# A change to a kernel

A Trainium2 kernel in raw Bass for eight cores. Each change is traced through the code before it is run; then its result is given, and at the end why.

## The inputs

From the reference program:

~~~python
D_MODEL = 1024
BATCH = 8
SEQ = 2048
DEPTH = 2
HEAD_DIM = 64
A_HEADS = 4
DILATED_PATTERNS = ((128, 1), (512, 4), (2048, 16))
WIN_BLOCK = 64
B_HEADS = 8
MLA_Q_LORA = 384
MLA_KV_LORA = 256
MLA_NOPE = 64
MLA_ROPE = 32
MLA_V = 64
ROPE_THETA = 10000.0
C_HEADS = 4
DIFF_QK = 32
DIFF_V = 64
D_FF = 2816
QUERY_BLOCK = 128
EPS = 1e-6
NEG_INF = -1e30
A_COLS = 3 * A_HEADS * HEAD_DIM
B_COLS = MLA_Q_LORA + MLA_KV_LORA + MLA_ROPE
C_COLS = 2 * (C_HEADS * 2 * DIFF_QK) + C_HEADS * DIFF_V
N_IN = A_COLS + B_COLS + C_COLS
D_MIX = A_HEADS * HEAD_DIM + B_HEADS * MLA_V + C_HEADS * DIFF_V
def setup_inputs(seed: int = 0) -> dict:
    key = jax.random.key(seed)
    ks = iter(jax.random.split(key, 32))
    f32 = jnp.float32
    def dense(shape, fan_in):
        return jax.random.normal(next(ks), shape, f32) * (fan_in ** -0.5)
    def gain(shape):
        return 1.0 + 0.02 * jax.random.normal(next(ks), shape, f32)
    return {
        "x": jax.random.normal(next(ks), (BATCH, SEQ, D_MODEL), f32),
        "positions": jnp.broadcast_to(jnp.arange(SEQ, dtype=jnp.int32), (BATCH, SEQ)),
        "ffn1_norm": gain((DEPTH, D_MODEL)),
        "ffn1_w_gate": dense((DEPTH, D_MODEL, D_FF), D_MODEL),
        "ffn1_w_up": dense((DEPTH, D_MODEL, D_FF), D_MODEL),
        "ffn1_w_down": dense((DEPTH, D_FF, D_MODEL), D_FF),
        "mix_norm": gain((DEPTH, D_MODEL)),
        "w_in": dense((DEPTH, D_MODEL, N_IN), D_MODEL),
        "mla_q_norm": gain((DEPTH, MLA_Q_LORA)),
        "mla_w_uq": dense((DEPTH, MLA_Q_LORA, B_HEADS * (MLA_NOPE + MLA_ROPE)), MLA_Q_LORA),
        "mla_kv_norm": gain((DEPTH, MLA_KV_LORA)),
        "mla_w_ukv": dense((DEPTH, MLA_KV_LORA, B_HEADS * (MLA_NOPE + MLA_V)), MLA_KV_LORA),
        "diff_lambda_q1": 0.1 * jax.random.normal(next(ks), (DEPTH, DIFF_QK), f32),
        "diff_lambda_k1": 0.1 * jax.random.normal(next(ks), (DEPTH, DIFF_QK), f32),
        "diff_lambda_q2": 0.1 * jax.random.normal(next(ks), (DEPTH, DIFF_QK), f32),
        "diff_lambda_k2": 0.1 * jax.random.normal(next(ks), (DEPTH, DIFF_QK), f32),
        "diff_head_norm": gain((DEPTH, DIFF_V)),
        "w_out": dense((DEPTH, D_MIX, D_MODEL), D_MIX),
        "ffn2_norm": gain((DEPTH, D_MODEL)),
        "ffn2_w_gate": dense((DEPTH, D_MODEL, D_FF), D_MODEL),
        "ffn2_w_up": dense((DEPTH, D_MODEL, D_FF), D_MODEL),
        "ffn2_w_down": dense((DEPTH, D_FF, D_MODEL), D_FF),
        "final_norm": gain((D_MODEL,)),
    }
~~~

## The kernel

This version passes the check below. Parts that the changes do not touch are left out, as marked.

~~~python
import math
import collections
import contextlib
import numpy as np
import ml_dtypes
import concourse.bass as bass
import concourse.mybir as mybir
from concourse.bass_utils import run_bass_kernel_spmd
F32 = mybir.dt.float32
BF16 = mybir.dt.bfloat16
F16 = mybir.dt.float16
I32 = mybir.dt.int32
AF = mybir.ActivationFunctionType
ALU = mybir.AluOpType
S = 2048
D = 1024
# ... lines 17 to 20 left out
TWO_PI = 2.0 * math.pi
# ... lines 22 to 36 stand in the diff
    rc[:, 0] = inv[pp % 16]
    rc[:, 1] = np.where((pp >= 96) & (pp % 32 < 16), -1.0, 1.0)
    rc[:, 2] = np.where(pp < 96, 0.5 * math.pi, 0.0)
    rc[:, 3] = EPS
    slopes = [2.0 ** (-(2 * h + 1)) for h in range(4)] + [2.0 ** (-(2 * h + 2)) for h in range(4)]
# ... lines 42 to 48 stand in the diff
    "mla_q_norm": [DEPTH, 384], "mla_w_uq": [DEPTH, 384, 768], "mla_kv_norm": [DEPTH, 256],
# ... lines 50 to 71 left out
        self.slot, self.freed = collections.defaultdict(int), set()
    def up(self, name, key, by=1):
        c = self.count[name] = self.count.get(name, 0) + by
        if self.dry:
            assert (name, key) not in self.mark, (name, key)
            self.mark[(name, key)] = c
        assert self.mark[(name, key)] == c, (name, key)
        return self.sem.get(name), by
    def free(self, s, key):
        assert self.dry or self.slot[key] == s
        self.freed.add(key)
        return self.sem.get("free%d" % s), 1
    def dma(self, name, key):
        return self.up(name, key, 16)
    def at(self, name, key):
        return 1 if self.dry else self.mark[(name, key)]
# ... lines 88 to 94 left out
        self.e, self.T, self.seen = e, T, {}
    def wait_ge(self, name, value):
        if value > self.seen.get(name, 0):
            if not self.T.dry:
                self.e.wait_ge(self.T.sem[name], value)
            self.seen[name] = value
class Slots:
    def __init__(self, T):
        self.T, self.i, self.prev, self.n = T, 0, {}, [0] * 4
    def take(self, key, s=None):
# ... lines 105 to 107 left out
        before = self.prev.get(s)
        self.prev[s] = key
        self.T.slot[key] = s
# ... lines 111 to 115 left out
def layout(arena_ap, ps, dr, out):
    t = L()
    t.dr, t.out, t.ps = dr, out, ps
    t.SL = [ps[:, i * 1024:(i + 1) * 1024] for i in range(4)]
    A = Arena(arena_ap, ARENA_WORDS)
    t.xT = A.alloc(8 * S * 4, F32).rearrange("p (c t) -> p c t", c=8)
    t.cst = A.alloc(384 * 4, F32)
    t.ones = A.alloc(128 * 2, BF16)
    t.ident = A.alloc(128 * 4, F32)
# ... lines 125 to 135 left out
    t.posk = t.cst[:, t.col["posk"]:t.col["posk"] + 16]
    t.den = [t.cst[:, t.col["den"] + 8 * i:t.col["den"] + 8 * i + 8] for i in range(2)]
# ... lines 138 to 143 left out
    t.diagA = z(140, 512 * 2, F16)
# ... lines 145 to 147 left out
    t.tmp0 = z(24, S * 4, F32)
    t.pqf = [z(o, 1024 * 4, F32) for o in (116, 136)]
# ... lines 150 to 155 stand in the diff
    t.wd = [z(88 + 3 * i, 12 * 128 * 2, BF16).rearrange("p (c f) -> p c f", c=12) for i in range(3)]
# ... lines 157 to 163 stand in the diff
    t.ckvn = z(76, 2 * S * 2, BF16).rearrange("p (c t) -> p c t", c=2)
# ... lines 165 to 168 left out
    t.accB = z(108, 1024 * 4, F32)
    t.bcB = z(112, 1024 * 4, F32)
    t.wukv = z(116, 2 * 1024 * 2, BF16).rearrange("p (c f) -> p c f", c=2)
    t.wqc = t.wst[1].rearrange("p (c h e) -> p c h e", c=3, h=8)
# ... lines 173 to 178 stand in the diff
    t.dist = z(0, 16 * 512 * 2, F16).rearrange("p (k q) -> p k q", k=16)
    t.PT += [z(28 + 2 * i, 1024 * 2, BF16) for i in range(2)]
    t.acc = [z(16 + 4 * i, 1024 * 4, F32) for i in range(2)]
    t.bc = z(24, 1024 * 4, F32)
# ... lines 183 to 188 left out
    t.yb = [z(4 + 4 * i, D * 4, F32) for i in range(4)]
# ... lines 190 to 220 stand in the diff
    _, qc, u = AC_SEQ[AC_END[g]][:3]
# ... lines 222 to 240 left out
def sp_program(e, t, T):
# ... lines 242 to 258 left out
    for l in range(DEPTH):
        for name, key, n in (("g1_", "ffn1_norm", 8), ("gm_", "mix_norm", 8), ("g2_", "ffn2_norm", 8),
                             ("gq_", "mla_q_norm", 3), ("gkv_", "mla_kv_norm", 2)):
# ... lines 262 to 266 left out
        for half in range(2):
            e.dma_start(out=t.cst[64 * half:64 * half + 64, gd:gd + 1], in_=g64,
                        allow_slow_non_contiguous=True).then_inc(*T.dma("cst", ("gdh", l, half)))
        for name, key in (("lq1_", "diff_lambda_q1"), ("lk1_", "diff_lambda_k1"),
                          ("lq2_", "diff_lambda_q2"), ("lk2_", "diff_lambda_k2")):
# ... lines 272 to 288 stand in the diff
        e.dma_start(out=t.dr["i_den"][g % 2].rearrange("(p i) -> p i", i=8), in_=t.den[g % 2]).then_inc(*T.dma("drt", key))
# ... lines 290 to 318 stand in the diff
                                in_=row[hh * 512:(hh + 1) * 512].partition_broadcast(64)).then_inc(
                                    *T.dma("bc", key if hh else (key, 0)))
# ... lines 321 to 327 stand in the diff
        key = ("u", 43, 1, th)
        w.wait_ge("full%d" % T.slot[key], T.at("full%d" % T.slot[key], key))
    e.dma_start(out=t.gfin, in_=t.dr["final_norm"].partition_broadcast(128)).then_inc(*T.dma("gfin", 0))
# ... lines 331 to 336 left out
def pool_program(e, t, T):
    w = Waits(e, T)
    np_, nd = 0, 0
    def full(key):
        return "full%d" % T.slot[key], T.at("full%d" % T.slot[key], key)
    def piece(l, i, c0, n):
# ... lines 343 to 345 left out
# ... lines 346 to 362 stand in the diff
        return full({0: ("cq", l, 1, 2), 1: ("ckv", l, 1, 1), 2: ("kpe", l, 1), 4: ("pj", l, "ak", 0, 1),
                     5: ("av", l, 3), 6: ("pj", l, "ck", 0, 1)}[i])
    for kind, l, which in STAGES:
        if kind == "ffn":
            f = 2 * l + which - 1
            pre = "ffn%d_" % which
            for g, (f0, nfc) in enumerate(GROUPS):
                for p in range(nfc // 2):
                    b = np_ % 2
                    if which == 2 and np_ % 11 == 0:
# ... lines 373 to 379 stand in the diff
                    e.dma_start(out=t.wgu[b][:, 0], in_=t.dr[pre + "w_gate"][l][:, fa:fa + 256].rearrange(
                        "(c p) f -> p c f", p=128)).then_inc(*T.dma("wgu%d" % b, ("g", np_)))
# ... lines 382 to 388 stand in the diff
                    if nd >= 3:
                        w.wait_ge(*full(("d", (nd - 3) // 16, (nd - 3) // 8 % 2, (nd - 3) % 8, 1)))
                    e.dma_start(out=t.wd[b][:, 0:nfc, :],
                                in_=t.dr[pre + "w_down"][l][f0 * 128:(f0 + nfc) * 128, dc * 128:(dc + 1) * 128].rearrange(
                                    "(c p) f -> p c f", p=128)).then_inc(*T.dma("wd%d" % b, nd))
# ... lines 394 to 396 left out
# ... lines 397 to 403 stand in the diff
        v = t.wst[0][:, 0:8 * 128].rearrange("p (c f) -> p c f", c=8)
        for i, (a, c0, n) in enumerate(((0, 1344, 96), (96, 1424, 16), (112, 1408, 16))):
            e.dma_start(out=v[:, :, a:a + n], in_=t.dr["w_in"][l][:, c0:c0 + n].rearrange("(c p) f -> p c f", p=128)).then_inc(
# ... lines 407 to 409 left out
        for c in range(3):
            for i, (a, c0, n) in enumerate(((0, 0, 96), (96, 80, 16), (112, 64, 16))):
                e.dma_start(out=t.wqc[:, c, :, a:a + n], in_=uq4[:, c, :, c0:c0 + n],
                            allow_slow_non_contiguous=True).then_inc(*T.dma("wst1", (l, 3) if (c, i) == (2, 2) else (l, 3, c, i)))
        piece(l, 4, 0, 384)
# ... lines 415 to 422 stand in the diff
                *T.dma("wout", l if c == 7 else (l, c)))
def pe_program(e, t, T):
    w = Waits(e, T)
    R = Slots(T)
    st = {"np": 0, "nd": 0, "s": 0}
    def slot(key, s=None):
        s, before = R.take(key, s)
        if before is not None:
            w.wait_ge("free%d" % s, T.at("free%d" % s, before))
        return s
    def freed(key):
        s = T.slot[key]
        w.wait_ge("free%d" % s, T.at("free%d" % s, key))
# ... lines 436 to 534 left out
    def prep(l, h, u):
# ... lines 536 to 545 left out
# ... lines 546 to 552 stand in the diff
                kt = (u - 8) * 8 + kk
# ... lines 554 to 560 left out
        for key in (("cq", l, 1, 2), ("ckv", l, 1, 1)):
# ... lines 562 to 593 left out
        for i, kind in ((4, "a"), (6, "c")):
# ... lines 595 to 613 left out
    def group_a(l):
        for kind in ("a", "c"):
            for nm in ("q", "k"):
                for p in range(2):
                    for th in range(2):
                        freed(("pj", l, kind + nm, p, th))
            for k4 in range(4):
# ... lines 621 to 651 stand in the diff
        def scores(i, s, start):
            _, qc, u, kt = AC_SEQ[i][:4]
# ... lines 654 to 659 left out
        for i in range(C0, AC_N + 4, 2):
# ... lines 661 to 678 left out
            for mp in range(2):
                for j in behind:
                    _, qc, u, kt, g, first, last = AC_SEQ[j]
# ... lines 682 to 686 left out
                    if first and mp == 1:
# ... lines 688 to 694 stand in the diff
        m = 3 * l + 2
        w.wait_ge("wout", T.at("wout", l))
        w.wait_ge("mixed", T.at("mixed", (l, 1, 1)))
# ... lines 698 to 722 left out
    for kind, l, which in STAGES:
# ... lines 724 to 739 left out
def act_program(e, t, T):
    w = Waits(e, T)
    st = {"np": 0, "k": 0}
    c_eps = cs(t, "rc", 1, 3)
    def full(key):
        s = T.slot[key]
        return s, "full%d" % s, T.at("full%d" % s, key)
    def freed(key):
        s = T.slot[key]
        w.wait_ge("free%d" % s, T.at("free%d" % s, key))
# ... lines 750 to 767 left out
        key = ("n", m, th)
# ... lines 769 to 837 left out
        for kind, scl, q, k, v_ in (("a", 0.125, t.qA, t.kA, t.vA), ("c", 32.0 ** -0.5, t.qC, t.kC, t.vC)):
# ... lines 839 to 855 left out
        key = ("nss", l, qc, p)
# ... lines 857 to 860 left out
        e.activation(t.rsn, t.rsn, AF.Exp, scale=-0.5).then_inc(*T.up("nrs", (l, qc, p)))
    def group_ac(l):
        for i in range(AC_N):
            key = ("sc", l, i)
            s, nm, v = full(key)
            if on_dve(i):
# ... lines 867 to 875 stand in the diff
# ... lines 876 to 891 left out
    for kind, l, which in STAGES:
# ... lines 893 to 906 left out
        e.activation(t.junk, t.SL[s], AF.Square, accum_out=sq_).then_inc(*T.up("ysq", tt))
        w.wait_ge("ysq", T.at("ysq", tt))
        e.activation(sq_, sq_, AF.Sqrt, bias=c_eps, scale=1.0 / D).then_inc(*T.up("yrt", tt))
def dve_program(e, t, T):
    w = Waits(e, T)
    st = {"np": 0, "k": 0}
    def full(key):
        s = T.slot[key]
        w.wait_ge("full%d" % s, T.at("full%d" % s, key))
        return s
    def freed(key):
        s = T.slot[key]
        w.wait_ge("free%d" % s, T.at("free%d" % s, key))
    def tables():
        r = slice(64, 128)
        tab, tmp, pi_ = t.tab0[r, :], t.tmp0[r, :], t.posi0[r, :]
        rc = [t.cst[r, t.col["rc"] + i:t.col["rc"] + i + 1] for i in range(3)]
# ... lines 924 to 940 left out
        e.tensor_tensor(tab, tab, tmp, ALU.add).then_inc(*T.up("tab", 5))
        w.wait_ge("tab", T.at("tab", 5))
# ... lines 943 to 955 stand in the diff
        w.wait_ge("sin", T.at("sin", 0))
        e.tensor_scalar(t.tab0[64:128, :], t.tab0[64:128, :], t.cst[64:128, t.col["rc"] + 1:t.col["rc"] + 2], None,
# ... lines 958 to 963 stand in the diff
            for a, b, nm in (("lq1_", "lk1_", "t1_"), ("lq2_", "lk2_", "t2_")):
                if last:
                    w.wait_ge("lam", T.at("lam", last))
# ... lines 967 to 970 left out
                last = (nm, l)
# ... lines 972 to 988 left out
    def ffn(l, which):
        f = 2 * l + which - 1
        m = 3 * l + (0 if which == 1 else 2)
        for g, (f0, nfc) in enumerate(GROUPS):
            for p in range(nfc // 2):
# ... lines 994 to 1000 left out
                for j, th in unit_order(first):
# ... lines 1002 to 1010 left out
# ... lines 1011 to 1017 stand in the diff
# ... lines 1018 to 1030 left out
        for nm, nchunk, dst in (("cq", 3, t.cqn), ("ckv", 2, t.ckvn)):
# ... lines 1032 to 1040 left out
        ra, rb = t.tab[0:32, 0:1024], t.tab[0:32, 1024:2048]
# ... lines 1042 to 1052 left out
    def evict(l, h, u):
# ... lines 1054 to 1075 left out
        else:
            k0 = (u - 8) * 8
            c0 = h % 2 * 64
            e.tensor_copy(t.vB[h % 2][:, k0:k0 + 8, c0:c0 + 64], o.rearrange("p (k e) -> p k e", k=8)).then_inc(*done)
# ... lines 1080 to 1085 stand in the diff
            ins = e.memset(t.vB[i][:, :, 64 - 64 * i:128 - 64 * i], 1.0)
# ... lines 1087 to 1089 left out
        for i in range(256 + 14):
# ... lines 1091 to 1101 left out
            if i >= 18 and i % 16 == 12:
                g = i // 16 - 1
                h, qh = g // 2, g % 2
                nr = slice(h % 2 * 64, h % 2 * 64 + 64)
                key = ("acc", "b", l, g)
                w.wait_ge("bc", T.at("bc", key))
                e.tensor_tensor(t.mixed[nr, 2 + h // 2, qh * 1024:(qh + 1) * 1024], t.accB[nr, :], t.bcB[nr, :],
                                ALU.mult).then_inc(*T.up("fin", key))
    def ones_v(kind, l, v):
# ... lines 1111 to 1126 stand in the diff
        nr = slice(g % 2 * 64, g % 2 * 64 + 64)
        a, bc = t.acc[g % 2][nr, :], t.bc[nr, :]
# ... lines 1129 to 1138 left out
            e.tensor_tensor(t.oC[nr, :], a[:, 0:512], a[:, 512:1024], ALU.add).then_inc(*T.up("osum", (l, g)))
# ... lines 1140 to 1142 left out
    def head_norm(l, qc, p):
        w.wait_ge("nrs", T.at("nrs", (l, qc, p)))
        e.scalar_tensor_tensor(t.mixed[:, 6 + p, qc * 512:(qc + 1) * 512], t.oC, cs(t, "gc_%d" % l), t.rsn,
                               ALU.mult, ALU.mult).then_inc(*T.up("mixed", (l, qc, p)))
# ... lines 1147 to 1157 stand in the diff
        else:
            ins.then_inc(*T.free(3, key))
    def group_ac(l):
# ... lines 1161 to 1175 stand in the diff
                w.wait_ge("dld%d" % (kt // 4), T.at("dld%d" % (kt // 4), (l, kind, qc)))
                v = t.SL[s].rearrange("p (m q) -> p m q", m=2)
# ... lines 1178 to 1189 stand in the diff
            for step in range(3):
# ... lines 1191 to 1213 left out
    for hh in range(2):
        ins = e.memset(t.blk[hh * 64:hh * 64 + 64, hh * 64:hh * 64 + 64], 1.0)
# ... lines 1216 to 1221 left out
    for kind, l, which in STAGES:
# ... lines 1223 to 1246 left out
def build():
    nc = bass.Bass("TRN2", target_bir_lowering=False)
    dr = {"x": nc.dram_tensor("x", [S, D], F32, kind="ExternalInput").ap(),
          "positions": nc.dram_tensor("positions", [S], I32, kind="ExternalInput").ap()}
# ... lines 1251 to 1261 stand in the diff
        arena = es.enter_context(nc.sbuf_tensor("arena", [128, ARENA_WORDS], F32))
        ps = es.enter_context(nc.psum_tensor("ps", [128, 4096], F32))
        t = layout(arena, ps, dr, out)
        T = Tally()
        for _ in range(2):
# ... lines 1267 to 1271 left out
        T.slot = dict(T.slot)
        T.dry, T.count = False, {}
        for name in names:
            T.sem[name] = es.enter_context(nc.semaphore("s_" + name))
        with nc.Block() as block:
# ... lines 1277 to 1280 left out
            def _(e):
                act_program(e, t, T)
            @block.vector
            def _(e):
                dve_program(e, t, T)
            @block.gpsimd
            def _(e):
                pool_program(e, t, T)
            @block.sync
            def _(e):
# ... lines 1291 to 1297 stand in the diff
    pos = np.asarray(inputs["positions"]).astype(np.int32)
    in_maps = []
    for b in range(8):
        m = dict(shared)
# ... lines 1302 to 1308 stand in the diff
    res = run_bass_kernel_spmd(nc, in_maps, core_ids=list(range(8)))
    return np.stack([np.asarray(r["out"], dtype=np.float32) for r in res.results], axis=0)
~~~

## The check

Each version is built for the chip and then run in the instruction-level simulator with its race detector on. The run must end, and the outputs must be finite and agree with the reference within bounds. A version can fail by a data race, a semaphore race, a deadlock, NaN or inf, wrong values, a read of memory that it has not written, or a refusal by the build. The simulator fills memory that was never written with NaN and refuses most reads of bytes that still belong to an earlier tile.

## Change 1, to the kernel above

~~~diff
--- before.py
+++ after.py
@@ -22,15 +22,19 @@
 GROUPS = ((0, 12), (12, 10))
 LAG = 3
 CB = 1440
+BAND = (((1, 0, 512, 0),), ((2, 0, 512, 0),), ((0, 0, 384, 0), (-2, 0, 128, 384)),
+        ((3, 128, 512, 128), (5, 384, 512, 0)), ((-1, 0, 256, 0), (4, 256, 512, 256)))
 def _host_consts():
     ident = np.eye(128, dtype=np.float32)
-    p = np.arange(128)[:, None]
-    j = np.arange(4096)[None, :]
-    dl = p - (j - 1920)
-    c = (np.abs(dl) <= 64).astype(np.float32)
-    c += ((dl % 4 == 0) & (np.abs(dl) <= 256)).astype(np.float32)
-    c += ((dl % 16 == 0) & (np.abs(dl) <= 1024)).astype(np.float32)
-    cmask = c.astype(ml_dtypes.bfloat16)
+    k = np.arange(128)[:, None]
+    band = np.zeros((128, 5, 512), dtype=np.float32)
+    for i, parts in enumerate(BAND):
+        for j, q0, q1, o0 in parts:
+            dl = 128 * j + k - np.arange(q0, q1)[None, :]
+            c = (np.abs(dl) <= 64).astype(np.float32) + ((dl % 4 == 0) & (np.abs(dl) <= 256))
+            band[:, i, o0:o0 + q1 - q0] = c
+    band = band.reshape(128, 2560).astype(ml_dtypes.bfloat16)
+    res = (np.abs(k - np.arange(128)[None, :]) <= 64).astype(ml_dtypes.bfloat16)
     inv = (np.float32(10000.0) ** (-np.arange(16, dtype=np.float32) / np.float32(16))).astype(np.float32)
     rc = np.zeros((128, 16), dtype=np.float32)
     pp = np.arange(128)
@@ -42,7 +46,7 @@
     diag = np.zeros((128, 8, 128), dtype=np.float16)
     for h, s in enumerate(slopes):
         diag[pp, h, pp] = -1024.0 * s
-    return ident, cmask, rc, diag.reshape(128, 1024)
+    return ident, band, res, rc, diag.reshape(128, 1024)
 PARAM_SHAPES = {
     "ffn1_norm": [DEPTH, D], "ffn1_w_gate": [DEPTH, D, DFF], "ffn1_w_up": [DEPTH, D, DFF],
     "ffn1_w_down": [DEPTH, DFF, D], "mix_norm": [DEPTH, D], "w_in": [DEPTH, D, NIN],
@@ -150,6 +154,8 @@
     t.ddif = z(97, 512 * 2, F16)
     t.dout = [z(98 + i, 512 * 2, F16) for i in range(2)]
     t.poski = z(141.375, 16 * 4, I32)
+    t.posri = z(141.4375, 16 * 4, I32)
+    t.posr = z(141.4375, 16 * 4, F32)
     t.lam = z(141.25, 32 * 4, F32)
     t.aT = z(32, 12 * S * 2, BF16).rearrange("p (c t) -> p c t", c=12)
     t.wgu = [z(o, 2 * 8 * 256 * 2, BF16).rearrange("p (g c f) -> p g c f", g=2, c=8) for o in (80, 128)]
@@ -157,7 +163,6 @@
     t.sg = [z(108 + 4 * i, 1024 * 4, F32) for i in range(2)]
     t.tab = z(32, S * 4, F32)
     t.mixed = z(32, 8 * S * 2, BF16).rearrange("p (c t) -> p c t", c=8)
-    t.cmask = z(56, 4096 * 2, BF16)
     t.wst = [z(128 + 6 * i, 8 * 384 * 2, BF16) for i in range(2)]
     t.PT = [z(120 + 2 * i, 1024 * 2, BF16) for i in range(4)]
     t.cqn = z(64, 3 * S * 2, BF16).rearrange("p (c t) -> p c t", c=3)
@@ -173,6 +178,17 @@
     t.qA = [z(64 + 4 * i, S * 2, BF16) for i in range(2)]
     t.kA = [z(72 + 4 * i, S * 2, BF16) for i in range(2)]
     t.vA = z(80, 16 * 384 * 2, BF16).rearrange("p (k r e) -> p k r e", k=16, r=2)
+    t.vR = [z(o, 16 * 192 * 2, BF16).rearrange("p (r e) -> p r e", r=16) for o in (32, 56)]
+    t.dres = z(0, 4 * 512 * 2, F16)
+    t.dband = [z(o, 5 * 512 * 2, F16).rearrange("p (k q) -> p k q", k=5) for o in (4, 9)]
+    t.bmask = [z(o, 512 * 2, BF16) for o in (28, 29, 30, 31, 138)]
+    t.rmask = z(26.25, 128 * 2, BF16)
+    t.resV = [[z(o, 512 * 4, F32) for o in (128, 130, 132, 134)], [z(o, 512 * 4, F32) for o in (38, 136, 62, 14)]]
+    t.resV0 = z(128, S * 4, F32)
+    t.rden = z(16, S * 4, F32)
+    t.den16 = z(26, 64 * 4, F32).rearrange("p (a q e) -> p a q e", a=2, q=4)
+    t.sA = [z(16 + 2 * i, 512 * 4, F32) for i in range(3)]
+    t.dstage = z(22, 512 * 4, F32)
     t.qC = [z(92 + 4 * i, S * 2, BF16) for i in range(2)]
     t.kC = [z(100 + 4 * i, S * 2, BF16) for i in range(2)]
     t.vC = z(108, 16 * 384 * 2, BF16).rearrange("p (k r e) -> p k r e", k=16, r=2)
@@ -190,31 +206,28 @@
     t.junk = z(20, D * 4, F32)
     t.ssq = z(24, 16 * 4, F32)
     return t
-_MASK = np.asarray(_host_consts()[1]).astype(np.float32)
 def b_steps():
     return [(h, qh, kt) for h in range(8) for qh in range(2) for kt in range(16)]
+def band_parts(qc, k):
+    return [(4 * qc + j, q0, q1, o0) for j, q0, q1, o0 in BAND[k] if 0 <= 4 * qc + j < 16]
 def ac_steps():
-    seq, g = [], 0
-    for kind, n in (("a", 2), ("c", 4)):
+    seq, g = [("r", p, s4) for p in range(2) for s4 in range(4)], 0
+    for kind, n, m in (("t", 2, 5), ("c", 4, 16)):
         for qc in range(4):
-            kts = list(range(16))
-            if kind == "a":
-                kts = [kt for kt in kts if _MASK[:, qc * 512 - 128 * kt + 1920:][:, 0:512].any()]
             for u in range(n):
-                seq += [(kind, qc, u, kt, g, kt == kts[0], kt == kts[-1]) for kt in kts]
+                seq += [(kind, qc, u, k, g, k == 0, k == m - 1) for k in range(m)]
                 g += 1
     return seq
 B_SEQ, AC_SEQ = b_steps(), ac_steps()
-AC_END = {x[4]: i for i, x in enumerate(AC_SEQ) if x[6]}
+AC_END = {x[4]: i for i, x in enumerate(AC_SEQ) if len(x) > 3 and x[6]}
 ENDS = {i: g for g, i in AC_END.items()}
 AC_N = len(AC_SEQ)
 UNIT_AT = {4: 0, 6: 1, 9: 2, 11: 3, 13: 4, 20: 5, 22: 6, 25: 7, 27: 8, 29: 9}
-def dist_loads(kind, qc):
-    first = min(i for i, x in enumerate(AC_SEQ) if x[:2] == (kind, qc))
-    need = sorted({x[3] // 4 for x in AC_SEQ if x[:2] == (kind, qc)})
-    return [(j, max([i for i in range(first) if AC_SEQ[i][3] // 4 == j], default=None)) for j in need]
+RES = 8
 C0 = next(i for i, x in enumerate(AC_SEQ) if x[0] == "c")
 NSS_AT = {AC_END[g] + 25: g for g in range(9, 22, 2)}
+def pt_of(i):
+    return i % 4 if i < C0 else (i - C0) % 6
 def on_dve(i):
     return i >= C0 and (i - C0) % 2 == 1
 def pair_of(g):
@@ -272,17 +285,17 @@
             e.dma_start(out=cs(t, name + str(l), 32), in_=t.dr[key][l].partition_broadcast(128),
                         allow_slow_non_contiguous=True).then_inc(*T.dma("cst", (name, l)))
     e.dma_start(out=t.diagA, in_=t.dr["c_diag"][:, 0:512]).then_inc(*T.dma("cst", "diagA"))
+    e.dma_start(out=t.posri, in_=t.dr["positions"].rearrange("(j r) -> j r", r=16)).then_inc(*T.dma("cst", "posr"))
     e.dma_start(out=t.poski, in_=t.dr["positions"].rearrange("(t p) -> p t", p=128),
                 allow_slow_non_contiguous=True).then_inc(*T.dma("cst", "all"))
     w.wait_ge("tab", T.at("tab", "sign"))
     e.dma_start(out=t.dr["i_tab"], in_=t.tab0[64:128, :]).then_inc(*T.dma("tabst", 0))
-    for n in range(64):
+    for n in range(68):
         w.wait_ge("dist", T.at("dist", n))
         e.dma_start(out=t.dr["i_dist"][n], in_=t.dout[n % 2]).then_inc(*T.dma("dst%d" % (n % 2), n))
-    def sums_out(kind, l, g, parts):
+    def sums_out(kind, l, g, filled, parts):
         key = ("acc", kind, l, g)
-        s = T.slot[key]
-        w.wait_ge("free%d" % s, T.at("free%d" % s, key))
+        w.wait_ge(*filled)
         for i, (dst, src) in enumerate(parts):
             e.dma_start(out=dst, in_=src).then_inc(*T.dma("den", key if i == len(parts) - 1 else (key, i)))
         w.wait_ge("rcp", T.at("rcp", key))
@@ -290,29 +303,45 @@
         w.wait_ge("drt", T.at("drt", key))
         if (kind, g) in (("b", 0), ("ac", 0)):
             return
-        old = ("acc", kind, l, g - 1)
-        w.wait_ge("fin", T.at("fin", old))
+        w.wait_ge("fin", T.at("fin", ("acc", kind, l, g - 1)))
+    def freed(key):
+        return "free%d" % T.slot[key], T.at("free%d" % T.slot[key], key)
     for l in range(DEPTH):
         key = ("d", 2 * l, 1, 7, 1)
         w.wait_ge("full%d" % T.slot[key], T.at("full%d" % T.slot[key], key))
         w.wait_ge("tabst", T.at("tabst", 0))
         e.dma_start(out=t.tab[64:128, :], in_=t.dr["i_tab"]).then_inc(*T.dma("tabld", l))
-        e.dma_start(out=t.cmask, in_=t.dr["c_mask"]).then_inc(*T.dma("cmask", l))
         for g in range(16):
             hh = g // 2 % 2
             dn = (1 - hh) * 64
-            sums_out("b", l, g, [(t.den[g % 2], t.accB[dn:dn + 1, :])])
+            sums_out("b", l, g, freed(("acc", "b", l, g)), [(t.den[g % 2], t.accB[dn:dn + 1, :])])
             e.dma_start(out=t.bcB[hh * 64:hh * 64 + 64, :], in_=t.dr["i_den"][g % 2].partition_broadcast(64)).then_inc(
                 *T.dma("bc", ("acc", "b", l, g)))
+        w.wait_ge(*freed(("av", l, 3)))
+        for p in range(2):
+            for kt in range(16):
+                e.dma_start(out=t.vR[p][8 * kt:8 * kt + 8], in_=t.vA[:, kt, p, :]).then_inc(*T.dma("vr%d" % p, (l, kt)))
         key = ("cv", l, 3)
         w.wait_ge("full%d" % T.slot[key], T.at("full%d" % T.slot[key], key))
+        e.dma_start(out=t.rmask, in_=t.dr["c_res"]).then_inc(*T.dma("rmask", l))
+        for k in range(5):
+            e.dma_start(out=t.bmask[k], in_=t.dr["c_band"][:, k * 512:(k + 1) * 512]).then_inc(*T.dma("bmask", (l, k)))
         e.dma_start(out=t.diagC, in_=t.dr["c_diag"][:, 512:1024]).then_inc(*T.dma("diagC", l))
+        for p in range(2):
+            w.wait_ge("dcp", T.at("dcp", (l, 4 * p + 3)))
+            for hh in range(2):
+                row = 64 - 64 * hh + 32 * p
+                for qc in range(4):
+                    e.dma_start(out=t.den16[hh * 64:hh * 64 + 64, p, qc], in_=t.rden[row:row + 1, qc * 512:(qc + 1) * 512]).then_inc(
+                        *T.dma("den16", (l, p, hh, qc)))
         for g in range(24):
             a = t.acc[g % 2]
             d = t.den[g % 2]
             row = t.dr["i_den"][g % 2]
             if g < 8:
-                sums_out("ac", l, g, [(d[0:64, :], a[64:65, 0:512]), (d[64:128, :], a[0:1, 512:1024])])
+                r = 32 * (g % 2)
+                sums_out("ac", l, g, ("dcp", T.at("dcp", (l, AC_END[g]))),
+                         [(d[0:64, :], t.dstage[64 + r:65 + r, :]), (d[64:128, :], t.dstage[r:r + 1, :])])
                 for hh in range(2):
                     key = ("acc", "ac", l, g)
                     e.dma_start(out=t.bc[hh * 64:hh * 64 + 64, 0:512],
@@ -321,7 +350,7 @@
             else:
                 hh = g % 2
                 dn = (1 - hh) * 64
-                sums_out("ac", l, g, [(d, a[dn:dn + 1, :])])
+                sums_out("ac", l, g, freed(("acc", "ac", l, g)), [(d, a[dn:dn + 1, :])])
                 e.dma_start(out=t.bc[hh * 64:hh * 64 + 64, :], in_=row.partition_broadcast(64)).then_inc(
                     *T.dma("bc", ("acc", "ac", l, g)))
     for th in range(2):
@@ -346,17 +375,32 @@
         v = t.wst[b][:, 0:8 * n].rearrange("p (c f) -> p c f", c=8)
         e.dma_start(out=v, in_=t.dr["w_in"][l][:, c0:c0 + n].rearrange("(c p) f -> p c f", p=128)).then_inc(
             *T.dma("wst%d" % b, (l, i)))
-    def load_dist(l, kind, end=4):
-        for qc in range(1 if (kind, end) == ("c", 4) else 0, end):
-            for j, last in dist_loads(kind, qc):
-                if last is None:
-                    w.wait_ge(*full(("cv", l, 3)))
-                else:
-                    key = ("sc", l, last)
+    def read(l, i):
+        key = ("sc", l, i)
+        w.wait_ge("free%d" % T.slot[key], T.at("free%d" % T.slot[key], key))
+    def dist_a(l):
+        w.wait_ge(*full(("cv", l, 3)))
+        e.dma_start(out=t.dres.rearrange("p (k q) -> p k q", k=4), in_=t.dr["i_dist"][64:68].rearrange("k p q -> p k q")).then_inc(
+            *T.dma("dldr", l))
+        for qc in range(4):
+            if qc >= 2:
+                read(l, AC_END[2 * qc - 3])
+            parts = [(k,) + x for k in range(5) for x in band_parts(qc, k)]
+            for i, (k, kt, q0, q1, o0) in enumerate(parts):
+                e.dma_start(out=t.dband[qc % 2][:, k, o0:o0 + q1 - q0], in_=t.dr["i_dist"][qc * 16 + kt][:, q0:q1]).then_inc(
+                    *T.dma("dldb%d" % (qc % 2), (l, qc) if i == len(parts) - 1 else (l, qc, i)))
+    def dist_c(l, qc):
+        for j in range(4):
+            if qc:
+                read(l, AC_END[8 + 4 * qc - 1] - 15 + 4 * j + 3)
+            else:
+                read(l, (RES - 1, AC_END[5], AC_END[7], AC_END[7])[j])
+                if j == 3:
+                    key = ("acc", "ac", l, 7)
                     w.wait_ge("free%d" % T.slot[key], T.at("free%d" % T.slot[key], key))
-                n = qc * 16 + 4 * j
-                e.dma_start(out=t.dist[:, 4 * j:4 * j + 4, :], in_=t.dr["i_dist"][n:n + 4].rearrange("k p q -> p k q")).then_inc(
-                    *T.dma("dld%d" % j, (l, kind, qc)))
+            n = qc * 16 + 4 * j
+            e.dma_start(out=t.dist[:, 4 * j:4 * j + 4, :], in_=t.dr["i_dist"][n:n + 4].rearrange("k p q -> p k q")).then_inc(
+                *T.dma("dld%d" % j, (l, "c", qc)))
     def used(l, i):
         if i == 3:
             return "pu", T.at("pu", (l, 7, 3))
@@ -373,7 +417,8 @@
                         i = AC_END[7]
                         w.wait_ge("pv", T.at("pv", ("ac", l, i)))
                     elif which == 2 and np_ % 11 == 1:
-                        w.wait_ge(*full(("cv", l, 3)))
+                        key = ("acc", "ac", l, 7)
+                        w.wait_ge("free%d" % T.slot[key], T.at("free%d" % T.slot[key], key))
                     elif np_ >= 2:
                         w.wait_ge(*full(("u", np_ - 2, 1, 1)))
                     fa = (f0 + 2 * p) * 128
@@ -382,7 +427,8 @@
                     e.dma_start(out=t.wgu[b][:, 1], in_=t.dr[pre + "w_up"][l][:, fa:fa + 256].rearrange(
                         "(c p) f -> p c f", p=128)).then_inc(*T.dma("wgu%d" % b, np_))
                     if which == 2 and np_ % 11 == 1:
-                        load_dist(l, "c", 4)
+                        for qc in range(1, 4):
+                            dist_c(l, qc)
                     np_ += 1
                 for dc in range(8):
                     b = nd % 3
@@ -397,7 +443,7 @@
         piece(l, 0, 768, 384)
         piece(l, 1, 1152, 256)
         for i in range(2):
-            w.wait_ge("dst%d" % i, T.at("dst%d" % i, 62 + i))
+            w.wait_ge("dst%d" % i, T.at("dst%d" % i, 66 + i))
         e.dma_start(out=t.wukv, in_=t.dr["mla_w_ukv"][l].rearrange("(c p) f -> p c f", p=128)).then_inc(
             *T.dma("wb", (l, "ukv")))
         w.wait_ge(*used(l, 0))
@@ -415,8 +461,8 @@
         piece(l, 5, 384, 384)
         piece(l, 6, CB, 384)
         piece(l, 7, CB + 384, 384)
-        load_dist(l, "a")
-        load_dist(l, "c", 1)
+        dist_a(l)
+        dist_c(l, 0)
         w.wait_ge("pv", T.at("pv", ("ac", l, AC_END[7])))
         for c in range(8):
             e.dma_start(out=t.wout[:, c, :], in_=t.dr["w_out"][l][c * 128:(c + 1) * 128, :]).then_inc(
@@ -546,7 +592,7 @@
         elif u < 8:
             n = u - 4
             for c in range(2):
-                ins = e.matmul(o[0:64, :], t.wukv[:, c, h * 128:h * 128 + 64], t.ckvn[:, c, n * 512:(n + 1) * 512],
+                ins = e.matmul(o, t.wukv[:, c, h * 128:h * 128 + 128], t.ckvn[:, c, n * 512:(n + 1) * 512],
                                start=(c == 0), stop=(c == 1))
         else:
             for kk in range(8):
@@ -621,31 +667,64 @@
                 freed((kind + "v", l, k4))
             w.wait_ge("vm", T.at("vm", (kind, l)))
         w.wait_ge("cst", T.at("cst", "all"))
+        for i in range(RES + 2):
+            if i < RES:
+                _, p, s4 = AC_SEQ[i]
+                s = slot(("sc", l, i), i % 2)
+                kv = t.kA[p].rearrange("p (j r) -> p r j", r=16)
+                qv = t.qA[p].rearrange("p (j r) -> p r j", r=16)
+                for n in range(4):
+                    for hh in range(2):
+                        rows = slice(hh * 64, hh * 64 + 64)
+                        c0 = hh * 512 + n * 128
+                        e.matmul(t.SL[s][:, c0:c0 + 128], kv[rows, 4 * s4 + n, :], qv[rows, 4 * s4 + n, :],
+                                 start=(n == 0), stop=False)
+                w.wait_ge("dldr", T.at("dldr", l))
+                for hh in range(2):
+                    h = 2 * p + hh
+                    ins = e.matmul(t.SL[s][:, hh * 512:(hh + 1) * 512], t.diagA[:, h * 128:(h + 1) * 128],
+                                   t.dres[:, s4 * 512:(s4 + 1) * 512], start=False, stop=True)
+                ins.then_inc(*T.up("full%d" % s, ("sc", l, i)))
+            if i >= 2:
+                _, p, s4 = AC_SEQ[i - 2]
+                x = slot(("ra", l, i - 2), 2 + i % 2)
+                w.wait_ge("vr%d" % p, T.at("vr%d" % p, (l, 15)))
+                w.wait_ge("msk", T.at("msk", (l, i - 2)))
+                for hh in range(2):
+                    for n in range(4):
+                        c0 = hh * 512 + n * 128
+                        ins = e.matmul(t.SL[x][:, c0:c0 + 128], t.vR[p][:, 4 * s4 + n, hh * 64:hh * 64 + 128],
+                                       t.PT[(i - 2) % 4][:, c0:c0 + 128], start=True, stop=True)
+                ins.then_inc(*T.up("pv", ("ac", l, i - 2)))
         st["s"] = 0
-        for i in range(C0 + LAG):
+        for i in range(RES, C0 + LAG):
             if i < C0:
-                kind, qc, u, kt, g, first, last = AC_SEQ[i]
-                key = ("sc", l, i)
-                s = slot(key, st["s"] % 3)
+                _, qc, p, k, g, first, last = AC_SEQ[i]
+                s = slot(("sc", l, i), st["s"] % 3)
                 st["s"] += 1
-                tk, tq = slice(kt * 128, (kt + 1) * 128), slice(qc * 512, (qc + 1) * 512)
+                for n, (kt, q0, q1, o0) in enumerate(band_parts(qc, k)):
+                    for hh in range(2):
+                        rows = slice(hh * 64, hh * 64 + 64)
+                        c0 = hh * 512 + o0
+                        e.matmul(t.SL[s][:, c0:c0 + q1 - q0], t.kA[p][rows, kt * 128:(kt + 1) * 128],
+                                 t.qA[p][rows, qc * 512 + q0:qc * 512 + q1], start=(n == 0), stop=False)
+                w.wait_ge("dldb%d" % (qc % 2), T.at("dldb%d" % (qc % 2), (l, qc)))
                 for hh in range(2):
-                    r = slice(hh * 64, hh * 64 + 64)
-                    e.matmul(t.SL[s][:, hh * 512:(hh + 1) * 512], t.kA[u][r, tk], t.qA[u][r, tq], start=True, stop=False)
-                w.wait_ge("dld%d" % (kt // 4), T.at("dld%d" % (kt // 4), (l, "a", qc)))
-                for hh in range(2):
-                    h = 2 * u + hh
-                    ins = e.matmul(t.SL[s][:, hh * 512:(hh + 1) * 512], t.diagA[:, h * 128:(h + 1) * 128], t.dist[:, kt, :],
-                                   start=False, stop=True)
-                ins.then_inc(*T.up("full%d" % s, key))
-            if i >= LAG:
-                kind, qc, u, kt, g, first, last = AC_SEQ[i - LAG]
+                    h = 2 * p + hh
+                    ins = e.matmul(t.SL[s][:, hh * 512:(hh + 1) * 512], t.diagA[:, h * 128:(h + 1) * 128],
+                                   t.dband[qc % 2][:, k, :], start=False, stop=True)
+                ins.then_inc(*T.up("full%d" % s, ("sc", l, i)))
+            if i >= RES + LAG:
+                _, qc, p, k, g, first, last = AC_SEQ[i - LAG]
                 if first:
                     slot(("acc", "ac", l, g), 3)
                 w.wait_ge("msk", T.at("msk", (l, i - LAG)))
-                for n in range(2):
-                    ins = e.matmul(t.SL[3][:, n * 512:(n + 1) * 512], t.vA[:, kt, u, n * 64:n * 64 + 128],
-                                   t.PT[(i - LAG) % 6][:, n * 512:(n + 1) * 512], start=first, stop=last)
+                parts = band_parts(qc, k)
+                for kt, q0, q1, o0 in parts:
+                    for hh in range(2):
+                        ins = e.matmul(t.SL[3][:, hh * 512 + q0:hh * 512 + q1], t.vA[:, kt, p, hh * 64:hh * 64 + 128],
+                                       t.PT[(i - LAG) % 4][:, hh * 512 + o0:hh * 512 + o0 + q1 - q0],
+                                       start=first, stop=last and kt == parts[-1][0])
                 ins.then_inc(*T.up("pv", ("ac", l, i - LAG)))
     def group_c(l):
         w.wait_ge("diagC", T.at("diagC", l))
@@ -688,7 +767,7 @@
                         slot(("acc", "ac", l, g), 3)
                     ins = e.matmul(t.SL[3][:, mp * 512:(mp + 1) * 512],
                                    t.vC[:, kt, u // 2, u % 2 * 64:u % 2 * 64 + 128],
-                                   t.PT[j % 6][:, mp * 512:(mp + 1) * 512], start=first, stop=last)
+                                   t.PT[pt_of(j)][:, mp * 512:(mp + 1) * 512], start=first, stop=last)
                     if mp == 1:
                         ins.then_inc(*T.up("pv", ("ac", l, j)))
     def w_out(l):
@@ -867,9 +946,30 @@
                 w.wait_ge("bias", T.at("bias", (l, i)))
             else:
                 w.wait_ge(nm, v)
-            if i >= 6:
-                w.wait_ge("pv", T.at("pv", ("ac", l, i - 6)))
-            e.activation(t.PT[i % 6], t.SL[s], AF.Exp).then_inc(*T.free(s, key))
+            old = i - 4 if i < C0 else max(i - 6, C0 - 1)
+            if old >= 0:
+                w.wait_ge("pv", T.at("pv", ("ac", l, old)))
+            e.activation(t.PT[pt_of(i)], t.SL[s], AF.Exp).then_inc(*T.free(s, key))
+            if 3 <= i < RES + 3:
+                _, p, s4 = AC_SEQ[i - 3]
+                x = T.slot[("ra", l, i - 3)]
+                w.wait_ge("pv", T.at("pv", ("ac", l, i - 3)))
+                for hh in range(2):
+                    row = 64 - 64 * hh + 32 * p
+                    ins = e.copy(t.rden[row:row + 1, :].rearrange("o (i r) -> o i r", r=16)[:, :, 4 * s4:4 * s4 + 4],
+                                 t.SL[x][row:row + 1, hh * 512:(hh + 1) * 512].rearrange("o (r i) -> o i r", r=4))
+                ins.then_inc(*T.up("dcp", (l, i - 3)))
+            g = ENDS.get(i - 4)
+            if g is not None and g < 8:
+                if g == 0:
+                    w.wait_ge("den16", T.at("den16", (l, 1, 1, 3)))
+                elif g >= 2:
+                    w.wait_ge("den", T.at("den", ("acc", "ac", l, g - 2)))
+                w.wait_ge("pv", T.at("pv", ("ac", l, AC_END[g])))
+                for hh in range(2):
+                    row = 64 - 64 * hh + 32 * (g % 2)
+                    ins = e.copy(t.dstage[row:row + 1, :], t.SL[3][row:row + 1, hh * 512:(hh + 1) * 512])
+                ins.then_inc(*T.up("dcp", (l, AC_END[g])))
             if i - 1 in NSS_AT:
                 head_scale(l, *pair_of(NSS_AT[i - 1]))
     def w_out(l):
@@ -943,13 +1043,21 @@
         e.tensor_scalar(tab, tab, -math.pi, math.pi, ALU.max, ALU.min).then_inc(*T.up("tab", 6))
     def distances(lo, hi):
         for n in range(lo, hi):
-            qc, kt = n // 16, n % 16
             if n >= 2:
                 w.wait_ge("dst%d" % (n % 2), T.at("dst%d" % (n % 2), n - 2))
             if n:
                 w.wait_ge("dist", T.at("dist", n - 1))
-            e.tensor_scalar(t.ddif, t.pqf[qc // 2][:, qc % 2 * 512:qc % 2 * 512 + 512], t.posk[:, kt:kt + 1], None,
-                            ALU.subtract).then_inc(*T.up("ddif", n))
+            if n < 64:
+                qc, kt = n // 16, n % 16
+                ins = e.tensor_scalar(t.ddif, t.pqf[qc // 2][:, qc % 2 * 512:qc % 2 * 512 + 512], t.posk[:, kt:kt + 1],
+                                      None, ALU.subtract)
+            else:
+                for i in range(8):
+                    r = 4 * (n - 64) + i // 2
+                    ins = e.tensor_scalar(t.ddif[:, i * 64:(i + 1) * 64],
+                                          t.pqf[i % 2].rearrange("p (j r) -> p r j", r=16)[:, r, :], t.posr[:, r:r + 1],
+                                          None, ALU.subtract)
+            ins.then_inc(*T.up("ddif", n))
             w.wait_ge("ddif", T.at("ddif", n))
             e.scalar_tensor_tensor(t.dout[n % 2], t.ddif, -1.0, t.ddif, ALU.mult, ALU.max).then_inc(*T.up("dist", n))
     def table_signs():
@@ -958,6 +1066,7 @@
                         ALU.mult).then_inc(*T.up("tab", "sign"))
     def lambdas():
         w.wait_ge("cst", T.at("cst", "all"))
+        e.tensor_scalar(t.posr, t.posri, 2.0 ** -10, None, ALU.mult)
         e.tensor_scalar(t.posk, t.poski, 2.0 ** -10, None, ALU.mult).then_inc(*T.up("posk", 0))
         last = None
         for l in range(DEPTH):
@@ -1011,7 +1120,7 @@
                     s = full(key)
                     e.tensor_tensor(t.aT[:, 2 * p + j, th * 1024:(th + 1) * 1024], t.sg[k % 2], t.SL[s],
                                     ALU.mult).then_inc(*T.free(s, key))
-                    if f == 0 and 4 <= k < 36:
+                    if f == 0 and 4 <= k < 38:
                         if k == 4:
                             w.wait_ge("pqf", T.at("pqf", 1))
                             w.wait_ge("posk", T.at("posk", 0))
@@ -1080,6 +1189,9 @@
     def recip(kind, l, g):
         key = ("acc", kind, l, g)
         w.wait_ge("den", T.at("den", key))
+        if kind == "ac" and g < 8:
+            e.tensor_tensor(t.den[g % 2], t.den[g % 2], t.den16[:, g % 2, g // 2, :], ALU.add).then_inc(*T.up("dsum", key))
+            w.wait_ge("dsum", T.at("dsum", key))
         e.reciprocal(t.den[g % 2], t.den[g % 2]).then_inc(*T.up("rcp", key))
     def group_b(l):
         for i in range(2):
@@ -1111,16 +1223,39 @@
         for p in range(2):
             ins = e.memset(v[:, :, p, 64:128], 1.0)
         ins.then_inc(*T.up("vm", (kind, l)))
-    def final_a(l, g):
-        kind, qc, u = AC_SEQ[AC_END[g]][:3]
-        key = ("acc", "ac", l, g)
-        a = t.acc[g % 2]
-        w.wait_ge("bc", T.at("bc", key))
+    def residues(l, i):
+        _, p, s4 = AC_SEQ[i]
+        x = T.slot[("ra", l, i)]
+        w.wait_ge("pv", T.at("pv", ("ac", l, i)))
+        w.wait_ge("dcp", T.at("dcp", (l, i)))
         for hh in range(2):
             nr = slice(hh * 64, hh * 64 + 64)
-            ins = e.tensor_tensor(t.mixed[nr, u, qc * 512:(qc + 1) * 512], a[nr, hh * 512:(hh + 1) * 512],
-                                  t.bc[nr, 0:512], ALU.mult)
-        ins.then_inc(*T.up("fin", key))
+            src = t.SL[x][nr, hh * 512:(hh + 1) * 512].rearrange("p (r i) -> p i r", r=4)
+            if p == 0:
+                ins = e.tensor_copy(t.resV0[nr, :].rearrange("p (i r) -> p i r", r=16)[:, :, 4 * s4:4 * s4 + 4], src)
+            else:
+                for qc in range(4):
+                    ins = e.tensor_copy(t.resV[1][qc][nr, :].rearrange("p (i r) -> p i r", r=16)[:, :, 4 * s4:4 * s4 + 4],
+                                        src[:, 32 * qc:32 * qc + 32, :])
+        ins.then_inc(*T.free(x, ("ra", l, i)))
+    def copy_a(l, g):
+        qc, p = g // 2, g % 2
+        if g >= 3:
+            w.wait_ge("fin", T.at("fin", ("acc", "ac", l, g - 3)))
+        w.wait_ge("den16", T.at("den16", (l, 1, 1, 3)))
+        w.wait_ge("pv", T.at("pv", ("ac", l, AC_END[g])))
+        freed(("ra", l, RES - 1))
+        w.wait_ge("dcp", T.at("dcp", (l, AC_END[g])))
+        for hh in range(2):
+            nr = slice(hh * 64, hh * 64 + 64)
+            ins = e.tensor_tensor(t.sA[g % 3][nr, :], t.SL[3][nr, hh * 512:(hh + 1) * 512], t.resV[p][qc][nr, :], ALU.add)
+        ins.then_inc(*T.free(3, ("acc", "ac", l, g)))
+    def final_a(l, g):
+        qc, p = g // 2, g % 2
+        key = ("acc", "ac", l, g)
+        w.wait_ge("bc", T.at("bc", key))
+        freed(key)
+        e.tensor_tensor(t.mixed[:, p, qc * 512:(qc + 1) * 512], t.sA[g % 3], t.bc[:, 0:512], ALU.mult).then_inc(*T.up("fin", key))
     def final_c(l, g, step):
         key = ("acc", "ac", l, g)
         qc, p = pair_of(g)
@@ -1147,11 +1282,10 @@
     def copy_acc(l, g, half):
         key = ("acc", "ac", l, g)
         if half != 1:
-            if g >= 2:
-                old = ("fin", ("acc", "ac", l, g - 2)) if g < 10 else ("osum", (l, g - 2))
-                w.wait_ge(old[0], T.at(*old))
+            old = ("fin", ("acc", "ac", l, 7)) if g < 10 else ("osum", (l, g - 2))
+            w.wait_ge(old[0], T.at(*old))
             w.wait_ge("pv", T.at("pv", ("ac", l, AC_END[g])))
-        cols = slice(0, 1024) if half is None else slice(half * 512, half * 512 + 512)
+        cols = slice(half * 512, half * 512 + 512)
         ins = e.tensor_copy(t.acc[g % 2][:, cols], t.SL[3][:, cols])
         if half == 0:
             ins.then_inc(*T.up("half", key))
@@ -1161,15 +1295,20 @@
         def ended(i, ago, lo, hi):
             g = ENDS.get(i - ago)
             return g if g is not None and lo <= g < hi else None
-        w.wait_ge("cmask", T.at("cmask", l))
+        w.wait_ge("rmask", T.at("rmask", l))
         for i in range(AC_N + 5):
-            if 2 <= i < C0 + 2:
-                kind, qc, u, kt = AC_SEQ[i - 2][:4]
+            if 2 <= i < RES + 2:
                 freed(("sc", l, i - 2))
-                pt = t.PT[(i - 2) % 6].rearrange("p (h q) -> p h q", h=2)
-                j0 = qc * 512 - 128 * kt + 1920
-                e.tensor_tensor(pt, pt, t.cmask[:, j0:j0 + 512].unsqueeze(1).broadcast_to([128, 2, 512]),
-                                ALU.mult).then_inc(*T.up("msk", (l, i - 2)))
+                pt = t.PT[(i - 2) % 4].rearrange("p (h q) -> p h q", h=8)
+                e.tensor_tensor(pt, pt, t.rmask.unsqueeze(1).broadcast_to([128, 8, 128]), ALU.mult).then_inc(
+                    *T.up("msk", (l, i - 2)))
+            elif RES + 2 <= i < C0 + 2:
+                k = AC_SEQ[i - 2][3]
+                w.wait_ge("bmask", T.at("bmask", (l, 4)))
+                freed(("sc", l, i - 2))
+                pt = t.PT[(i - 2) % 4].rearrange("p (h q) -> p h q", h=2)
+                e.tensor_tensor(pt, pt, t.bmask[k].unsqueeze(1).broadcast_to([128, 2, 512]), ALU.mult).then_inc(
+                    *T.up("msk", (l, i - 2)))
             if i < AC_N and on_dve(i):
                 kind, qc, u, kt = AC_SEQ[i][:4]
                 s = full(("sc", l, i))
@@ -1178,12 +1317,16 @@
                 e.scalar_tensor_tensor(v, t.dist[:, kt, :].unsqueeze(1).broadcast_to([128, 2, 512]),
                                        -1024.0 * 2.0 ** (-(2 * u + 2)), v, ALU.mult, ALU.add).then_inc(
                                            *T.up("bias", (l, i)))
+            if 4 <= i < RES + 4:
+                residues(l, i - 4)
             if (g := ended(i, 4, 0, 8)) is not None:
-                copy_acc(l, g, None)
-            if (g := ended(i, 9, 0, 23)) is not None:
+                copy_a(l, g)
+            if (g := ended(i, 7, 0, 8)) is not None:
                 recip("ac", l, g)
-            if (g := ended(i, 15, 0, 8)) is not None:
+            if (g := ended(i, 11, 0, 8)) is not None:
                 final_a(l, g)
+            if (g := ended(i, 9, 8, 23)) is not None:
+                recip("ac", l, g)
             if (g := ended(i, 4, 8, 24)) is not None:
                 for half in range(2):
                     copy_acc(l, g, half)
@@ -1251,11 +1394,12 @@
     for k, shp in PARAM_SHAPES.items():
         dr[k] = nc.dram_tensor(k, shp, F32, kind="ExternalInput").ap()
     dr["c_ident"] = nc.dram_tensor("c_ident", [128, 128], F32, kind="ExternalInput").ap()
-    dr["c_mask"] = nc.dram_tensor("c_mask", [128, 4096], BF16, kind="ExternalInput").ap()
+    dr["c_band"] = nc.dram_tensor("c_band", [128, 2560], BF16, kind="ExternalInput").ap()
+    dr["c_res"] = nc.dram_tensor("c_res", [128, 128], BF16, kind="ExternalInput").ap()
     dr["c_rc"] = nc.dram_tensor("c_rc", [128, 16], F32, kind="ExternalInput").ap()
     dr["c_diag"] = nc.dram_tensor("c_diag", [128, 1024], F16, kind="ExternalInput").ap()
     dr["i_tab"] = nc.dram_tensor("i_tab", [64, S], F32, kind="Internal").ap()
-    dr["i_dist"] = nc.dram_tensor("i_dist", [64, 128, 512], F16, kind="Internal").ap()
+    dr["i_dist"] = nc.dram_tensor("i_dist", [68, 128, 512], F16, kind="Internal").ap()
     dr["i_den"] = nc.dram_tensor("i_den", [2, 1024], F32, kind="Internal").ap()
     out = nc.dram_tensor("out", [S, D], F32, kind="ExternalOutput").ap()
     with contextlib.ExitStack() as es:
@@ -1291,7 +1435,7 @@
                 sp_program(e, t, T)
     return nc
 def kernel(**inputs):
-    ident, cmask, rc, diag = _host_consts()
+    ident, band, res16, rc, diag = _host_consts()
     nc = build()
     shared = {k: np.ascontiguousarray(np.asarray(inputs[k], dtype=np.float32)) for k in PARAM_SHAPES}
     x = np.asarray(inputs["x"], dtype=np.float32)
@@ -1302,7 +1446,8 @@
         m["x"] = np.ascontiguousarray(x[b])
         m["positions"] = np.ascontiguousarray(pos[b])
         m["c_ident"] = ident
-        m["c_mask"] = cmask
+        m["c_band"] = band
+        m["c_res"] = res16
         m["c_rc"] = rc
         m["c_diag"] = diag
         in_maps.append(m)
~~~

### Trace

1. Diff order, no judgement.
- Host constants: `cmask` becomes `band` [128,2560] and `res` [128,128].
- Layout: adds `posr`, `vR`, `dres`, `dband`, `bmask`, `rmask`, `resV`, `rden`, `den16`, `sA`, `dstage` at arena offsets; drops `t.cmask`.
- `ac_steps`: 8 residue steps, then 40 band steps, then C; `pt_of` sets the PT ring.
- SP: `posri` load, 68 distance stores, changed `sums_out`, `vR` copies, mask loads, `den16` loads.
- Pool: `dist_a`, `dist_c`, changed waits for `wgu` and `dst`.
- PE: a 128-row `wukv` matmul, residue and band loops in SL[0..3].
- ACT: PT waits, `dcp` copies.
- DVE: distances 64..67, `posr`, `dsum`, `residues`, `copy_a`, `final_a`, masks.
- Build and host: DRAM names and shapes.

2. Do the BAND pieces cover every key within 256? With `dl = 128*j + k - q`, j=-2 needs q below 128, j=-1 below 256, j=0 below 384, j=1 and 2 all of 512, j=3 from 128, j=4 from 256, j=5 from 384. The tuples say exactly that, and packed columns do not collide. The stride-16 term becomes |j-j'| ≤ 64 inside a residue, which is `res`. Multiplicities match the old mask.

3. Is `posr` written before use? `posri` is loaded ahead of the `("cst","all")` DMA, so that total includes it. DVE converts in place before the `posk` increment, and `k == 4` waits on `posk`. Bytes 144832..144896 begin where `poski` ends. Distances are now 34 k-steps, 4..37, two each by the constant; group counts give 44 units, so the range exists. The loop body on hidden lines cannot be seen.
`pqf[1]` at 136 overlaps `wst[1]`, but pool's last `wd` load waits for a down-projection that needs DVE's unit 43, after distance 67.

4. Residue scores: for each `hh`, `start=(n == 0)` clears that bank's bits and n=1..3 land on other columns, bits clear, so they overwrite. The diag matmul then adds over all 512. The Trainium skill's PSUM page gives this bit rule. Sound.

5. Band scores at qc=0: `band_parts(0,2)` drops j=-2 and `band_parts(0,4)` drops j=-1. So columns 384:512 and 0:256 receive only the diag matmul, reading `dband[0]` bytes that `dist_a` never loaded for qc=0. These are leftovers in arena 4..9 KiB, whose earlier owner is on hidden lines. Do they reach an output? The PV loop uses the same `band_parts`, taking columns o0..o0+q1-q0, so PT columns 384:512 (k=2) and 0:256 (k=4) are never used. An exp there could overflow, but it stays in discarded columns. A side risk of E or G. At qc=3 the gaps hold qc=1's values, finite.

6. PV accumulation: k=0 is one part of 512 columns with `start=first`, so both banks are written whole; later parts add. Setting `stop` only on the last part leaves values alone.

7. Deadlock on SL[3]? PE at i=END+4 emits scores END+4, then waits for the previous acc slot. ACT at i=END+4 needs `pv` of END, already issued, and then does `dcp`; DVE at END+4 runs `copy_a` after `dcp`. The slot frees.
For C, `dist_c(l,0)` j=0 waits on residue step 7's free only. DVE biases of kt 1 and 3 need only dld0, so `copy_a` for g=7 at C0+3 is reached, which frees j=3. No cycle.

8. Arena reuse in the new stage. `sA` (16..22) and `dstage` (22..24) overlie `rden` and both writers wait for the last `den16`. `dist` j=1 waits AC_END[5], the last reader of `dband[0]` being g=5; j=2 waits AC_END[7]; j=3 waits for acc 7, covering `resV[1][3]` at 14..16. `bmask` 28..31 precede PT[4..5]; ACT there waits `pv` of at least C0-1, which follows the last mask multiply. `resV[1][0]` at 38..40 is mixed chunk 1's second half, read at g=1 and overwritten at g=5.

9. ACT and DVE on one bank: `residues` and `copy_a` wait on `dcp`, ACT waits on `pv`. `dstage` rows are reused two groups later behind `den`. ACT start rows 64, 0, 96, 32 are quadrant starts. Ordered and legal.

10. `vR` is a new consumer of `vA`. SP executes `w.wait_ge(*freed(("av", l, 3)))` and then `in_=t.vA[:, kt, p, :]`, 192 columns per (kt, p): 64 V, 64 ones, 64 V. Flat order fits: partition 16a+r of tile kt goes to `vR[p][8*kt+a, r]`. Shape differences occur already in the `den` DMA, whose sides are [128,8] and [1,1024].
Who writes the middle 64 columns? `ones_v` on DVE: `e.memset(v[:, :, p, 64:128], 1.0)` followed by `T.up("vm", (kind, l))`. Does anything on SP wait for `vm`? The SP text around the copies shows only the `av` free; the next wait, the `cv` full, comes after the copies are issued. PE's `group_a` waits for `freed((kind + "v", l, k4))` and separately for `vm`, so the kernel treats them as two events.

11. Could the `av` free imply `vm`? The projection loop carrying `t.vA` is `for kind, scl, q, k, v_ in (("a", 0.125, t.qA, t.kA, t.vA), ...)` in `act_program`, so the `av` free appears to be ACT's. ACT waits for PE's `av` matmuls, and PE waits for `vm` only later, in `group_a`.
On DVE, `ones_v` has no wait in its body. Its `vC` target, 108..120, overlies `accB` and `bcB`, which DVE reads in `group_b` until `fin` of g=15. The natural call place is therefore after `group_b`; the call itself is on hidden lines. SP's last DVE contacts before the copies are `rcp` of g=15 and `fin` of g=14, both earlier than that point.
No chain from the memset to the DMA is visible. The DMA may read the ones columns while or before DVE sets them; the denominators would then also be wrong. PE's own `vm` wait comes too late for an already issued copy.

12. Other new reads. `wukv` with 128 columns writes `o` on 128 partitions: 64 nope columns and 64 V columns of the head, legal; its evict is hidden. `den16` order (hh, p, qc) matches `d[0:64]` and `d[64:128]`. `c_band` and `c_res` are named alike in build and host.

13. Weighing. The finding met first is the `vR` copy reading `vA[:, :, p, 64:128]` with only the `av` wait, against DVE's memset ordered only by `vm`. It depends on the hidden call place and on who frees `av`, but printed lines point to ACT and to a late memset. The unloaded `dband[0]` columns come later and look harmless to outputs. The forecast is a data race between the DVE memset and the SP DMA.

Verdict before the run: it fails with a data race (chance of passing: 25 in 100).

### Result

The version deadlocked.

~~~text
DeadlockException: Deadlock detected!
simulate(): machine quiescent with 5 timeline(s) still parked — deadlock:
  Core 0: ACT waits for PE, PE waits for ACT.
  Core 0: ACT is stuck at I-20976 (EventSemaphore, just before kernel.py:952): s_full0 (Sem100) is 180 and must be >= 181. PE I-5343 (Matmult, kernel.py:714) would add 1, but comes 15 instructions after I-5328, where PE is stuck; 461 more instructions would add to it.
  Core 0: PE is stuck at I-5328 (EventSemaphore, just before kernel.py:696): s_free3 (Sem190) is 60 and must be >= 61. ACT I-21927 (Activation, kernel.py:938) would add 1, but comes 951 instructions after I-20976, where ACT is stuck; 171 more instructions would add to it.
  Core 0: DVE is stuck at I-25608 (EventSemaphore, just before kernel.py:1238): s_dcp (Sem113) is 5 and must be >= 6. ACT I-20980 (TensorCopy, kernel.py:959) would add 1, but comes 4 instructions after I-20976, where ACT is stuck; 26 more instructions would add to it.
  Core 0: PL is stuck at I-28502 (EventSemaphore, just before kernel.py:390): s_free0 (Sem187) is 180 and must be >= 184. ACT I-20977 (Activation, kernel.py:952) would add 1, but comes 1 instruction after I-20976, where ACT is stuck; 461 more instructions would add to it.
  Core 0: SP is stuck at I-29185 (EventSemaphore, just before kernel.py:335): s_dcp (Sem113) is 5 and must be >= 8. ACT I-20980 (TensorCopy, kernel.py:959) would add 1, but comes 4 instructions after I-20976, where ACT is stuck; 26 more instructions would add to it.
~~~

## Why change 1 failed

Another version passed the same check. Against the failing version (the hunks that bear on the fault; 3 others are left out):

~~~diff
--- before.py
+++ after.py
@@ -224,6 +227,7 @@
 AC_N = len(AC_SEQ)
 UNIT_AT = {4: 0, 6: 1, 9: 2, 11: 3, 13: 4, 20: 5, 22: 6, 25: 7, 27: 8, 29: 9}
 RES = 8
+DEN_AT = {3: (0,), 4: (1,), 5: (2,), 6: (3,), 7: (4, 5, 6, 7)}
 C0 = next(i for i, x in enumerate(AC_SEQ) if x[0] == "c")
 NSS_AT = {AC_END[g] + 25: g for g in range(9, 22, 2)}
 def pt_of(i):
@@ -949,16 +954,21 @@
             old = i - 4 if i < C0 else max(i - 6, C0 - 1)
             if old >= 0:
                 w.wait_ge("pv", T.at("pv", ("ac", l, old)))
-            e.activation(t.PT[pt_of(i)], t.SL[s], AF.Exp).then_inc(*T.free(s, key))
-            if 3 <= i < RES + 3:
-                _, p, s4 = AC_SEQ[i - 3]
-                x = T.slot[("ra", l, i - 3)]
-                w.wait_ge("pv", T.at("pv", ("ac", l, i - 3)))
+            if RES <= i < C0:
+                cols = band_cols(*AC_SEQ[i][1::2][:2])
+                e.activation(t.PT[pt_of(i)].rearrange("p (h q) -> p h q", h=2)[:, :, cols],
+                             t.SL[s].rearrange("p (h q) -> p h q", h=2)[:, :, cols], AF.Exp).then_inc(*T.free(s, key))
+            else:
+                e.activation(t.PT[pt_of(i)], t.SL[s], AF.Exp).then_inc(*T.free(s, key))
+            for j in DEN_AT.get(i, ()):
+                _, p, s4 = AC_SEQ[j]
+                x = T.slot[("ra", l, j)]
+                w.wait_ge("pv", T.at("pv", ("ac", l, j)))
                 for hh in range(2):
                     row = 64 - 64 * hh + 32 * p
                     ins = e.copy(t.rden[row:row + 1, :].rearrange("o (i r) -> o i r", r=16)[:, :, 4 * s4:4 * s4 + 4],
                                  t.SL[x][row:row + 1, hh * 512:(hh + 1) * 512].rearrange("o (r i) -> o i r", r=4))
-                ins.then_inc(*T.up("dcp", (l, i - 3)))
+                ins.then_inc(*T.up("dcp", (l, j)))
             g = ENDS.get(i - 4)
             if g is not None and g < 8:
                 if g == 0:
~~~

The cycle sits at the end of the residue loop. PE's trip i=9 runs `slot(("ra", l, i - 2), 2 + i % 2)` for residue 7. Slot 3 was last held by residue 5, so PE waits for that free (`s_free3` 60, needs 61). DVE's `residues(l, 5)` gives it, but first waits for `("dcp", (l, 5))`: `s_dcp` is 5, residues 0 to 4, and must be 6.

ACT makes that copy under `if 3 <= i < RES + 3:`, at i=8, after the exp for score 8. Score 8 is the first band score, and PE issues it only after the residue loop, that is, after residue 7. ACT therefore waits for `s_full0` 181 and PE for ACT. SP (`dcp` 8, the p=1 wait) and Pool (`s_free0` 184) are bystanders.

`DEN_AT`, with `for j in DEN_AT.get(i, ()):`, cures it. Residues 4 to 7 are copied in ACT's trip 7, after exp 7 and before the wait on score 8. Slot 2 frees through residue 4, slot 3 through residue 5.

A chip would hang too: the code's semaphore waits form a closed cycle, and the Trainium skill's page on debugging hangs lists unsatisfiable semaphore waits as a cause.

The trace in hindsight. Step 7 asked "Deadlock on SL[3]?" and followed only the `acc` slots and C, closing with "No cycle." It never ran the `ra` slots. The printed `AC_SEQ[i - 3]` on ACT, `2 + i % 2` on PE and `w.wait_ge("dcp", T.at("dcp", (l, i)))` in `residues` give the cycle for trips 8 and 9. Step 9 treated the `dcp` wait purely as bank protection.

Steps 10, 11 and 13 forecast a race on `vA`. Step 11 placed the memset after `group_b` from the address of `vC`, 108 to 120, but `vA` is at 80 to 92, clear of `accB`. In the failing run PE was past its waits on `vm` and `vr1`, so the memset and the copies had both run, and the result names no race. Unprinted lines decide their order.

Step 5's unloaded `dband` columns would be read by the failing version's band matmuls, but the run stopped before the first band score, so it could not report them. In the passing version ACT's exp takes only the columns `cols` that `band_cols` returns; its body is not printed.

To carry over. When one engine runs a step several trips late and that step must precede the freeing of slots that an earlier loop on another engine still needs, trace the last trips across the loop boundary. Check that the late step does not sit behind a wait on the following loop's first product.
